# A change to a kernel

A Trainium2 kernel in raw Bass. Each change is traced through the code before it is run; then its result is given, and at the end why.

## The inputs

From the reference program:

~~~python
D_MODEL = 2048
BATCH = 1
SEQ = 512
DEPTH = 2
CHUNK = 64
HEAD_DIM = 64
D_MIX = D_MODEL
A_HEADS = (D_MIX // 2) // HEAD_DIM
A_WIDTH = A_HEADS * HEAD_DIM
A_LEFT_CHUNKS = 8
A_BAND = (A_LEFT_CHUNKS + 1) * CHUNK
MAX_REL_DIST = 128
B_HEADS = (D_MIX - A_WIDTH) // HEAD_DIM
B_WIDTH = B_HEADS * HEAD_DIM
B_KV_HEADS = max(1, B_HEADS // 8)
B_KV_WIDTH = B_KV_HEADS * HEAD_DIM
B_WINDOW = 128
B_BAND_CHUNKS = max(1, B_WINDOW // CHUNK)
B_BAND = B_BAND_CHUNKS * CHUNK
ROPE_THETA = 10000.0
EPS = 1e-6
NEG = -1e30
COL_SIZES = [A_WIDTH, A_WIDTH, A_WIDTH, A_WIDTH, B_WIDTH, B_KV_WIDTH, B_KV_WIDTH, B_WIDTH]
D_IN = sum(COL_SIZES)
SPLITS = [int(v) for v in np.cumsum(COL_SIZES)[:-1]]
kernel_name = "hybrid_chunked_relbias_swa_sink_gated"
_drawn_inputs = setup_inputs
def setup_inputs(seed: int = 0) -> dict:
    key = jax.random.key(seed)
    ks = jax.random.split(key, 8)
    x = jax.random.normal(ks[0], (BATCH, SEQ, D_MODEL), jnp.float32)
    norm_g = 1.0 + 0.02 * jax.random.normal(ks[1], (DEPTH, D_MODEL), jnp.float32)
    w_in = jax.random.normal(ks[2], (DEPTH, D_MODEL, D_IN), jnp.float32) * (D_MODEL ** -0.5)
    a_rel_bias = 0.1 * jax.random.normal(ks[3], (DEPTH, A_HEADS, 2 * MAX_REL_DIST + 1), jnp.float32)
    b_sinks = 0.5 * jax.random.normal(ks[4], (DEPTH, B_HEADS), jnp.float32)
    w_out = jax.random.normal(ks[5], (DEPTH, D_MIX, D_MODEL), jnp.float32) * (D_MIX ** -0.5)
    final_norm_g = 1.0 + 0.02 * jax.random.normal(ks[6], (D_MODEL,), jnp.float32)
    return {"x": x, "norm_g": norm_g, "w_in": w_in, "a_rel_bias": a_rel_bias,
            "b_sinks": b_sinks, "w_out": w_out, "final_norm_g": final_norm_g}
def setup_inputs(seed=0):
    import zlib
    import numpy as np
    out = dict(_drawn_inputs(seed))
    spreads = {}
    factors = {'norm_g': 8.0, 'a_rel_bias': 8.0, 'b_sinks': 8.0, 'final_norm_g': 2.79}
    for name, (base, spread) in spreads.items():
        noise = np.random.default_rng([zlib.crc32(name.encode()), seed]).standard_normal(out[name].shape)
        drawn = base * np.exp(spread * noise) if base else spread * noise
        out[name] = __import__('jax').numpy.asarray(drawn.astype(out[name].dtype))
    for name, factor in factors.items():
        out[name] = (out[name] * factor).astype(out[name].dtype)
    return out
~~~

## The kernel

This version passes the check below. Parts that the changes do not touch are left out, as marked.

~~~python
from contextlib import ExitStack
import numpy as np
import concourse.bass as bass
from concourse import mybir
F32 = mybir.dt.float32
F32R = mybir.dt.float32r
ALU = mybir.AluOpType
ACT = mybir.ActivationFunctionType
P = 128
SEQ = 512
D_MODEL = 2048
DEPTH = 2
# ... lines 13 to 25 left out
PAIRS = A_WIDTH // P
PTS = 4
# ... lines 28 to 37 left out
V_LAYER = PAIRS + 1
ROPES = PAIRS + 1
# ... lines 40 to 42 left out
SUM_END = (OUT_TILES // 2, OUT_TILES // 2 - 1)
SUM_K = 5
CHUNKS = (("s", 0), ("s", 1), ("s", 2), ("s", 3), ("s", 4), ("p", 0), ("p", 1), ("p", 2))
BLOCKS = 7 * P
PLAIN = 4 * P
N_PLAIN = KT // 2 - SUM_K
SUM_PLACES = 3
SUM_TURNS = tuple(len(range(p, SUM_K, SUM_PLACES)) for p in range(SUM_PLACES))
PLAIN_FIRST = (SUM_PLACES * BLOCKS, SUM_PLACES * BLOCKS + PLAIN, SUM_PLACES * BLOCKS - PLAIN)
W11, W12, S3, W22, S1, S2, S4 = range(7)
# ... lines 53 to 59 stand in the diff
IN_FIRST = (0, PLAIN, PLAIN + BLOCKS, PLAIN + 2 * BLOCKS, PLAIN + 3 * BLOCKS)
IN_TURNS = (1, 2, 2, 2, 1)
HI_AHEAD = 3
LO_AHEAD = 2
# ... lines 64 to 69 stand in the diff
PV_A = (8, 14)
HALF_OUT_AT = (8, 14)
SUM_HALVES_AT = (12, 15)
TANH_AT, TURN_V_AT, GATE_AT = 3, 4, 5
HI_Q_AT, LO_Q_AT, HI_K_AT, LO_K_AT = 11, 12, 12, 13
SCORES_B = (2, 5, 8, 11, 15, 18, 21, 24, 28, 31, 34, 37, 41, 44, 47, 50)
TURN_AT = 3
VALUES_AT = 5
TILES_B = (("q", 2), ("q", 3), ("g", 0), ("q", 4), ("q", 5), ("g", 1), ("q", 6), ("q", 7),
           ("g", 2), ("g", 3), ("g", 4), ("g", 5), ("g", 6), ("g", 7))
# ... lines 80 to 92 left out
def trunk(nc, xT, w, rb, sinks, gains, cos, sin, eye, flip, ext, xs, ys, out):
    with ExitStack() as ctx:
# ... lines 95 to 98 left out
        def sem(name):
            return ctx.enter_context(nc.semaphore(name))
# ... lines 101 to 113 left out
        k_st = sb("k_st", [P, 2, 2, SEQ], F32R)
# ... lines 115 to 151 left out
        k_hi2, k_lo2 = k_st[:, 0, :, :], k_st[:, 1, :, :]
# ... lines 153 to 179 left out
        h_sum_lo = sem("h_sum_lo")
# ... lines 181 to 194 left out
        nsink_set = sem("nsink_set")
        acc_done = [sem("acc_done0"), sem("acc_done1")]
        ms_done = sem("ms_done")
        sqrt_done = sem("sqrt_done")
        root_done = sem("root_done")
        spread_done = sem("spread_done")
        rstd_done = sem("rstd_done")
        tanh_done = sem("tanh_done")
        gate_done = sem("gate_done")
        q_hi_done = sem("q_hi_done")
# ... lines 205 to 210 stand in the diff
        v_turned = sem("v_turned")
        v_hi_done = sem("v_hi_done")
        v_done = sem("v_done")
        strips_in = sem("strips_in")
        s_done = sem("s_done")
        biased = sem("biased")
        low_biased = sem("low_biased")
        exp_done = sem("exp_done")
        den_done = sem("den_done")
        rden_done = sem("rden_done")
# ... lines 221 to 256 left out
        def pair_a(L, a):
            return L * (2 * PAIRS) + a
# ... lines 259 to 278 left out
        def chunk(c):
            return slice(c * KC * P, (c + 1) * KC * P)
        def att_a(L, a):
            return pair_a(L, a), L * V_LAYER + a, step_a(L, a)
        def xy_tile(j):
            if isinstance(j, int):
                return xy[:, j, :]
            return xy[:, bass.ds(j, 1), :].rearrange("p o s -> p (o s)")
        def turned_views(pt, ps, e):
            i = e % QT
            first = pt[:, i * P:(i + 1) * P]
            dst = bass.AP(tensor=first.tensor, offset=first.offset,
                          ap=[list(first.ap[0]), [PT_STEP, i + 1], [1, P]])
# ... lines 292 to 299 left out
        def turned_b(n):
            return [(keys, slice(j0 * 256, (j0 + nj) * 256)) for j0, nj, keys in runs(n)]
# ... lines 302 to 310 left out
        def tokens(h):
            return slice(h * SEQ // 2, (h + 1) * SEQ // 2)
# ... lines 313 to 317 left out
        k_f = k_st[:, :, :, :].rearrange("p a h c -> p (a h c)")
        def nth(L, o):
            return sum(SUM_END[l] - SUM_FIRST for l in range(L)) + o - SUM_FIRST
        def place(i):
            kind, n = CHUNKS[i]
            if kind == "s":
                return slice(n % SUM_PLACES * BLOCKS, (n % SUM_PLACES + 1) * BLOCKS)
            return slice(PLAIN_FIRST[n], PLAIN_FIRST[n] + PLAIN)
        def block_of(buf, n, b):
            first = n % SUM_PLACES * BLOCKS + b * P
            return buf[:, first:first + P]
        def y_sum(part, j):
# ... lines 330 to 333 left out
            first = (2048 if i == 3 else 0) + (part * 2 + r) * SEQ
            return buf[:, first:first + SEQ]
# ... lines 336 to 346 left out
        def in_place(i):
            kind, n = IN_CHUNKS[i]
            first = IN_FIRST[IN_PLACE[i]]
            return slice(first, first + (BLOCKS if kind == "s" else PLAIN))
        def in_block(buf, i, b):
            first = IN_FIRST[IN_PLACE[i]] + b * P
            return buf[:, first:first + P]
# ... lines 354 to 358 left out
        def in_passed(eng, L, u, j):
            half, i = divmod(j, 8)
            if i == 7:
                eng.wait_ge(proj_done, tile0(L) + (u * 4) + (2 * half + 3))
            else:
                eng.wait_ge(in_done, L * (IN_PAIRS * 7 + PTS - 1) + (u * 14 + (half * 7 + i + PTS - 14)))
# ... lines 365 to 384 left out
        def carry_wait(eng):
            eng.sem_inc(carried, 1)
        @block.sync
        def _(sp):
# ... lines 389 to 397 left out
            def swap(L, r, tile, src):
                sp.wait_ge(proj_free, tile + 1)
                carry_wait(sp)
                if r:
                    sp.wait_ge(rope_done, L * ROPES + r)
                    carry_wait(sp)
                for i in range(4):
                    sp.dma_start(t_sw[32 * i:32 * i + 32, :], src[32 * (i ^ 1):32 * (i ^ 1) + 32, :]).then_inc(swapped, 16)
            def load_residual(L, j, par):
                with sp.If(L < 1):
                    rows = xT[:, j, :] if isinstance(j, int) else xT[:, bass.ds(j, 1), :].rearrange("p o s -> p (o s)")
# ... lines 409 to 422 left out
            def load_place(l, o, i, lows):
# ... lines 424 to 426 left out
                first = place(i).start
                t, q = divmod(c if kind == "s" else SUM_K + c, PTS)
                sp.dma_start(raw_f[:, first:first + PLAIN], w[n + t][:, q * PLAIN:(q + 1) * PLAIN]
                             ).then_inc((sum_in[c % SUM_PLACES] if kind == "s" else plain_in[c]), 16)
            def load_out(l):
                exchange(l, 1)
                for o in range(SUM_FIRST, SUM_END[l]):
# ... lines 434 to 439 left out
                    for par in range(2):
                        sp.sem_inc(w_in[par], 16)
# ... lines 442 to 453 left out
                else:
                    exchange(l, OUT_TILES // 2 - 1)
            def load_in(T, L, u, j):
                T = T + u * 4
                i = j % 8
                kind, c = IN_CHUNKS[i]
                t, q = divmod(c if kind == "s" else IN_SUM_K + c, PTS)
                first = in_place(i).start
                rows = w_v[bass.ds((T + (j // 8 * 2 + t)) * P, P), q * PLAIN:(q + 1) * PLAIN]
# ... lines 463 to 468 stand in the diff
                sp.dma_start(ys[bass.ds(a * P, P), :], xy[:, Y_STAGE, :]).then_inc(y_kept, 16)
            def load_chunk(n, c):
                sp.dma_start(w_raw[:, n % 2, chunk(c)], w[n][:, chunk(c)]).then_inc(w_first[n][c], 16)
            def load_x(c):
                k, n = X_FIRST[c], X_TILES[c]
                sp.dma_start(xy[:, k:k + n, :], xT[:, k:k + n, :]).then_inc(x_in[c], 16)
            sp.sem_inc(y_kept, 16)
            for c in range(PTS):
                pieces = [i for i in range(len(X_TILES)) if X_FIRST[i] // KC == c]
# ... lines 478 to 490 left out
            for c in range(PTS):
                sp.wait_ge(w_lo_done, c + 1)
                load_chunk(2, c)
            with sp.Fori(0, DEPTH) as L:
                T = tile0(L)
                with sp.If(L > 0):
                    prefetch(T, 0)
                prefetch(T, 1)
                for j in range(4):
# ... lines 500 to 505 stand in the diff
                    for j in range(Y_BEHIND, Y_BEHIND + 16):
# ... lines 507 to 512 stand in the diff
                for j in range(Y_BEHIND, 16):
                    load_in(T, L, PAIRS - 1, j)
                for par in range(2):
                    sp.sem_inc(w_in[par], 32)
                for s in range(2):
# ... lines 518 to 528 stand in the diff
                for s in range(4):
                    prefetch(T + A_SLOTS, s)
                    if s > 0:
                        swap(L, s - 1, T + (A_SLOTS + s - 1), t_q if s == 2 else t_k)
                for s in range(len(TILES_B)):
                    prefetch(T + (A_SLOTS + 4), s)
                    if s > 0 and TILES_B[s - 1][0] == "q":
                        b = TILES_B[s - 1][1]
                        swap(L, b + 1, queries_tile(T, b), t_queries(b))
                sp.wait_ge(q_done, pair_b(L, PAIRS))
                carry_wait(sp)
                with sp.If(L > 0):
                    sp.wait_ge(x_stored, 16 * OUT_TILES)
                for s in range(2):
# ... lines 543 to 545 left out
                carry_wait(sp)
# ... lines 547 to 559 left out
        def _(pe):
# ... lines 561 to 580 left out
                if count is not None:
                    mm.then_inc(count, 1)
            def wait_bank(T, s):
                pe.wait_ge(proj_free, T + (s - 1))
            def turn_v(v):
                pe.wait_ge(proj_free, v)
                for t in range(QT):
                    mm = pe.transpose(ps_o[0][:, t * P:(t + 1) * P], t_v[:, t * P:(t + 1) * P], eye_sb[:, :])
                mm.then_inc(v_turned, 1)
            def scores_a(g, v, e0, e):
# ... lines 591 to 597 stand in the diff
                dst = score_bank(e)[:, 0:n]
                qs = q_st[:, h, i * P:(i + 1) * P]
                if i == 0:
                    both = score_bank(e)[:, 0:2 * P].rearrange("p (w c) -> p w c", w=2)
                    pe.matmul(both, qs, k_st[:, :, h, 0:P], start=True, stop=True).then_inc(s_done, 1)
                    return
                pe.matmul(dst, qs, k_hi2[:, h, 0:n], start=True, stop=False)
                pe.matmul(dst, qs, k_lo2[:, h, 0:n], start=False, stop=True).then_inc(s_done, 1)
            def turn_a(e0, e):
                i = e % QT
# ... lines 608 to 618 left out
                    pe.wait_ge(o_sum, g * 2 + 1)
                pe.wait_ge(pt_done, e0 + (h + 1) * QT)
                for kt in range(QT):
                    for part in (pt_hi, pt_lo):
                        mm = pe.matmul(ps_o[0][:, kt * P:SEQ], a_v[:, kt, h * P:(h + 1) * P],
                                       part[:, kt * (PT_STEP + P):kt * PT_STEP + SEQ],
                                       start=(kt == 0 and part is pt_hi), stop=(kt == QT - 1 and part is pt_lo))
                mm.then_inc(o_done, 1)
            def scores_b(L, n):
                D = n // E_B
                if n % E_B == 0:
                    pe.wait_ge(q_done, pair_b(L, 2 * D + 2))
                if n == 0:
                    pe.wait_ge(k_done, L * V_LAYER + V_LAYER)
                pe.wait_ge(biased, step_b(L, n))
                for j, c, keys in blocks(n):
                    for r in range(2):
                        dst = ps_s[j][:, r * 256:(r + 1) * 256].rearrange("p (w c) -> p w c", w=2)[:, :, 0:keys]
                        mm = pe.matmul(dst, q_b[:, r, c, :, :].rearrange("p h c -> p (h c)"),
                                       k_st[:, :, D // 2, (c + 1) * CHUNK - keys:(c + 1) * CHUNK], start=True, stop=True,
                                       skip_group_check=True)
                mm.then_inc(s_done, 1)
            def turn_b(L, n):
                pe.wait_ge(normed, step_b(L, n) + 1)
                pe.wait_ge(pt_done, step_b(L, n) - 1)
                for j, c, keys in blocks(n):
                    for r in range(2):
# ... lines 646 to 648 left out
            def values_b(L, n):
                kv = n // E_B // 2
                if n == 0:
                    pe.wait_ge(v_done, L * V_LAYER + V_LAYER)
# ... lines 653 to 662 left out
            def attend(att, p):
                g, v, e0 = att
# ... lines 665 to 677 left out
            def unit(T, att):
                for s in range(4):
                    if s > 1:
                        wait_bank(T, s)
                    for pt in range(PTS):
                        p = s * PTS + pt
                        attend(att, p)
# ... lines 685 to 687 left out
            def sum_products_in(L, pair, i, n):
# ... lines 689 to 695 left out
                pe.wait_ge(h_sum_lo, (L * IN_SUM_K + H_ORDER.index(n) + 1) * 2)
# ... lines 697 to 700 left out
                for dst, b, hi, lo in products:
                    first = n == 0 and b in (W11, S1)
                    last = n == IN_SUM_K - 1 and dst not in (c11, c12, c21)
                    wh = in_block(hi_f, i, b)
                    pe.matmul(dst, wh, hi, start=first, stop=False, skip_group_check=True)
# ... lines 706 to 708 left out
            def plain_products_in(pair, i, j):
                (c1, c2), _ = in_banks(pair)
                first = in_place(i).start
                for r, dst in enumerate((c1[:, :], c2[:, :])):
                    for k in range(2):
                        row = 2 * IN_SUM_K + 2 * j + k
                        cols = slice(first + (2 * r + k) * P, first + (2 * r + k + 1) * P)
                        last = j == KT // 2 - IN_SUM_K - 1 and k == 1
# ... lines 717 to 723 left out
            def unit_sums(T, L, u, att):
                for p in range(16):
                    attend(att, p)
                    if p == TURN_V_AT:
                        turn_v(T)
                    i = p % 8
                    kind, n = IN_CHUNKS[i]
                    q = pair_in(L, u, p)
                    if i == 0:
                        pe.wait_ge(in_summed, q * 4 + 4)
                    if i == 1:
                        pe.wait_ge(rows_added, q * 2 + (2 * L + 2))
                    pe.wait_ge(w_lo_done, T * PTS + (p + 1))
                    if kind == "s":
                        sum_products_in(L, p // 8, i, n)
                    else:
                        plain_products_in(p // 8, i, n)
# ... lines 741 to 783 left out
            def sum_products(L, o, n):
# ... lines 785 to 795 left out
                for dst, b, hi, lo in products:
                    first = n == 0 and b in (W11, W12, W22, S1)
                    wh = block_of(hi_f, n, b)
                    mm = pe.matmul(dst, wh, hi, start=first, stop=False, skip_group_check=True)
# ... lines 800 to 803 left out
            def plain_products(L, o, i, j):
                (c1, c2), _ = sum_banks(o)
                first = place(i).start
                for r, dst in enumerate((c1[:, :], c2[:, :])):
                    for k in range(2):
                        row = 2 * SUM_K + 2 * j + k
                        cols = slice(first + (2 * r + k) * P, first + (2 * r + k + 1) * P)
# ... lines 811 to 836 left out
            pe.sem_inc(proj_done, 1)
            pe.sem_inc(rows_done, PTS - 1)
# ... lines 839 to 841 left out
            for L in range(DEPTH):
# ... lines 843 to 855 left out
                with pe.Fori(1, PAIRS) as u:
                    unit_sums(T + u * 4, L, u, att_a(L, u - 1))
                pe.wait_ge(in_summed, (L + 1) * (IN_PAIRS * 4) + 4)
                unit(T + A_SLOTS, att_a(L, PAIRS - 1))
# ... lines 860 to 887 left out
        def _(act):
# ... lines 889 to 908 left out
            def hi_q(src_ready, g):
                src_ready()
                for h in range(2):
                    rows = slice(64 * h, 64 * h + 64)
                    dst = q_st[rows, h, :].rearrange("p (t c) -> p t c", t=QT)
                    src = t_q[rows, :].rearrange("p (t c) -> p t c", t=QT)
                    last = copy(dst, src[:, :, ::-1], scale=SCALE)
                last.then_inc(q_hi_done, 1)
            def hi_q_b(L, b, t):
                act.wait_ge(rope_done, L * ROPES + (b + 2))
                for h in range(2):
# ... lines 920 to 929 stand in the diff
                if e == QT:
                    act.wait_ge(o_done, g * 2 + 1)
                act.wait_ge(turned, e0 + (e + 1))
                dst, src = turned_views(pt_hi, ps_t[0], e)
                copy(dst, src).then_inc(pt_hi_done, 1)
            def hi_p_b(L, n):
                act.wait_ge(turned, step_b(L, n) + 1)
                for keys, cols in turned_b(n):
                    last = copy(pt_b[0][0:keys, n % 2, cols], ps_t[n % 2][0:keys, cols])
                last.then_inc(pt_hi_done, 1)
# ... lines 940 to 948 left out
            def softmax_b(L, n, other):
# ... lines 950 to 953 left out
                other()
# ... lines 955 to 968 left out
            def half_out_b(L, n):
                act.wait_ge(o_done, out_b(L, n) + 1)
                for h in range(2):
                    last = copy(t_halves(n, slice(64 * h, 64 * h + 64)), out_cols(n, slice(64 - 64 * h, P - 64 * h), h))
# ... lines 973 to 976 left out
            def attend(att, p, tile, other=lambda: None):
                g, v, e0 = att
# ... lines 979 to 982 left out
                if p not in TURN_A:
                    other()
                if p in SCORES_A:
                    exp_a(e0, SCORES_A.index(p))
                if p in TURN_A:
                    other()
                if p in HALF_OUT_AT:
                    half_out(g, HALF_OUT_AT.index(p), tile)
            def attend_b(L, point, other=lambda: None):
# ... lines 992 to 996 left out
                for n in scores:
                    softmax_b(L, n, other)
                if not scores:
                    other()
            def square(L, j, half, par):
                act.wait_ge(x_ready, L * KT + (j + 1))
                act.wait_ge(acc_done[par], L * (KT // 2 - par) + half)
                nc.scalar.activation(sq[par], xy_tile(j), ACT.Square).then_inc(sq_done, 1)
            def scale_h(L, first, last):
                if first == 0:
                    act.wait_ge(h_lo_done, L * KT + KT)
                    if L > 0:
                        act.wait_ge(x_stored, 16 * OUT_TILES)
                for k in h_tiles()[first:last]:
                    nc.scalar.activation(xy[:, k, :], xy[:, k, :], ACT.Copy,
                                         scale=gain_sb[:, L * KT + k:L * KT + k + 1]).then_inc(h_scaled, 1)
            def hi_h_sums(L, m):
                if m == 0:
# ... lines 1015 to 1021 stand in the diff
                for n in range(first, last):
                    act.wait_ge(y_summed, (L * SUM_K + n + 1) * 4)
                    for j in (2 * n, 2 * n + 1):
                        copy(y_sum(0, j), xy[:, j, :]).then_inc(y_sum_hi, 1)
            def hi_place(l, o, i):
                kind, n = CHUNKS[i]
                if kind == "s":
                    act.wait_ge(w_summed, (nth(l, o) * SUM_K + n + 1) * 4)
                else:
                    act.wait_ge(plain_in[n], (nth(l, o) + 1) * 16)
# ... lines 1032 to 1062 left out
            def hi_in(T, L, u, j):
                i = j % 8
                kind, n = IN_CHUNKS[i]
                if kind == "s":
                    act.wait_ge(in_wsum, (pair_in(L, u, j) * IN_SUM_K + (n + 1)) * 4)
                else:
                    act.wait_ge(in_raw[IN_PLACE[i]], raw_count(L, u, j))
                in_passed(act, L, u, j - 4)
                copy(hi_f[:, in_place(i)], raw_f[:, in_place(i)]).then_inc(w_hi_done, 1)
            def hi_next(T, L, c):
                if c == 0:
                    act.wait_ge(w_in[0], T * 8 + 16)
                in_passed(act, L, PAIRS - 1, 12 + c)
                copy(w_hi[:, 0, chunk(c)], w_raw[:, 0, chunk(c)]).then_inc(w_hi_done, 1)
            def copy_p1(L, u, p):
                q = pair_in(L, u, p)
# ... lines 1079 to 1088 stand in the diff
                    if p == HALF_OUT_AT[0]:
                        act.wait_ge(h_sum_lo, (L + 1) * (2 * IN_SUM_K))
# ... lines 1091 to 1096 stand in the diff
                        hi_v_a(att[1])
                    if p % 8 == SUM_AT:
                        copy_p1(L, u, p)
                    if p == HI_Q_AT:
                        hi_q(lambda: act.wait_ge(proj_free, T + 1), g)
                    if p == HI_K_AT:
                        hi_k(lambda: act.wait_ge(proj_free, T + 2))
            def unit(T, L, att, nxt):
                hi_next(T, L, PTS - 1)
                for s in range(4):
                    for pt in range(PTS):
                        p = s * PTS + pt
                        attend(att, p, PAIRS - 1, lambda: split_w(T, s + 1, pt))
                        if p == TANH_AT:
                            gate(T - 2, t_gate)
                        if p == TURN_V_AT:
                            hi_v_a(att[1])
                        duties(T, L, p, nxt)
            def duties(T, L, p, nxt):
                kind, g = nxt
                if kind == "a_first":
                    if p == 12:
                        hi_q(lambda: act.wait_ge(proj_free, T + 1), g)
# ... lines 1120 to 1126 stand in the diff
                for point in points:
                    if point == 0:
                        hi_q_b(L, 1, t_k)
                    attend_b(L, point, lambda: split(point))
                    if point == 1:
                        hi_v_b(L * V_LAYER + PAIRS)
                    if point in Q_AT:
                        for i in range(2):
                            hi_q_b(L, Q_AT.index(point) * 2 + 2 + i, t_queries(i))
                    if point and point % PTS == 0:
# ... lines 1137 to 1159 left out
            for L in range(DEPTH):
                T = tile0(L)
                load_table(1)
                for c in range(PTS):
# ... lines 1164 to 1169 left out
                    for k in range(c * KC, (c + 1) * KC):
                        if L < 1:
                            if k in X_FIRST:
                                act.wait_ge(x_in[X_FIRST.index(k)], 16)
                                act.sem_inc(x_ready, X_TILES[X_FIRST.index(k)])
# ... lines 1175 to 1186 left out
                act.sem_inc(w_hi_done, PTS)
# ... lines 1188 to 1200 left out
                for s in (2, 3):
                    for pt in range(PTS):
                        p = s * PTS + pt
                        if p == 2 * PTS + 2:
                            root(L)
                        if s == 2:
                            split_w(T, 3, pt)
                        if p in SCALE_AT:
                            scale_h(L, *SCALE_AT[p])
                        if p in H_SUMS_AT:
                            hi_h_sums(L, H_SUMS_AT.index(p))
# ... lines 1212 to 1220 stand in the diff
                parts = (part_done, L * (PTS - 1))
                def hi_y(k):
                    if k == 0:
                        act.wait_ge(y_back, 16 * (L + 1))
                    if k % KC == 0 and k // KC < PTS - 1:
                        act.wait_ge(rows[0], rows[1] + (k // KC + 1))
                    if k == KT - KC:
                        act.wait_ge(proj_done, O + 1)
                    if k in (0, KT - 2, KT - 1):
                        act.wait_ge(y_done, pair_b(L, PAIRS - 1) + {0: -1, KT - 2: 0, KT - 1: 1}[k])
                    copy(act_hi[:, k, :], xy[:, k, :]).then_inc(y_hi_done, 1)
                def hi_ys(first, last):
                    for k in range(first, last):
# ... lines 1234 to 1265 left out
                carry_wait(act)
# ... lines 1267 to 1292 left out
        def _(dve):
# ... lines 1294 to 1306 left out
            def lo_q(g):
                dve.wait_ge(q_hi_done, g + 1)
                for h in range(2):
                    own, other = slice(64 * h, 64 * h + 64), slice(64 - 64 * h, 128 - 64 * h)
                    dst = q_st[other, h, :].rearrange("p (t c) -> p t c", t=QT)
                    hi = q_st[own, h, :].bitcast(F32).rearrange("p (t c) -> p t c", t=QT)
                    src = t_q[own, :].rearrange("p (t c) -> p t c", t=QT)
                    last = low(dst, src[:, :, ::-1], hi, SCALE)
                last.then_inc(q_done, 1)
            def lo_q_b(L, b, t):
                dve.wait_ge(q_hi_done, pair_b(L, b) + 1)
                for h in range(2):
                    own, other = slice(64 * h, 64 * h + 64), slice(64 - 64 * h, 128 - 64 * h)
# ... lines 1320 to 1330 stand in the diff
                dve.wait_ge(v_hi_done, v + 1)
                low(a_v[:, :, 64:192].rearrange("p t (r c) -> p t r c", r=2),
                    ps_o[0][:, :].rearrange("p (t r c) -> p t r c", t=QT, r=2),
                    v_st[:, 0:1024].bitcast(F32).rearrange("p (t r c) -> p t r c", t=QT, c=64)[:, :, 0::3, :]
                    ).then_inc(v_done, 1)
            def lo_v_b(v):
                dve.wait_ge(v_hi_done, v + 1)
                src = ps_o[0][:, :].rearrange("p (t g c) -> p g t c", t=QT, g=2)
                hi = v_own[:, :, :, 0:64].bitcast(F32)
                low(v_own[:, :, :, 64:P], src, hi)
                low(v_shift[64:P, :, 1:QT, 64:P], src[0:64, :, 1:QT, :], hi[0:64, :, 1:QT, :])
                low(v_shift[0:64, :, 1:QT, 64:P], src[64:P, :, 0:QT - 1, :], hi[64:P, :, 0:QT - 1, :]).then_inc(v_done, 1)
            def bias_a(v, i0, e0, e):
# ... lines 1344 to 1348 left out
                carry_wait(dve)
                bias = strips[:, e // QT, SEQ - n:SEQ]
                if e % QT == 0:
# ... lines 1352 to 1354 left out
                    carry_wait(dve)
# ... lines 1356 to 1360 left out
            def bias_b(L, n):
# ... lines 1362 to 1364 left out
                carry_wait(dve)
# ... lines 1366 to 1376 left out
            def normalise_b(L, n):
# ... lines 1378 to 1383 left out
                for j0, nj, keys in runs(n):
                    rows = probs[:, n % 2, j0 * 256:(j0 + nj) * 256].rearrange("p (b c) -> p b c", c=P)[:, :, 0:keys]
                    first = rden[:, n % 2, j0 * 2:(j0 + nj) * 2]
                    inverse = bass.AP(tensor=first.tensor, offset=first.offset,
                                      ap=[list(first.ap[0]), [1, nj * 2], [0, keys]])
                    last = nc.vector.tensor_tensor(rows, rows, inverse, ALU.mult)
# ... lines 1390 to 1404 left out
            def sum_halves_b(L, n):
                dve.wait_ge(o_half, out_b(L, n) + 1)
                D, e = divmod(n, E_B)
                for h in range(2):
                    rows = slice(64 * h, 64 * h + 64)
                    y = xy[rows, PAIRS + 2 * D:PAIRS + 2 * D + 2, e * P:(e + 1) * P].rearrange("p r (j c) -> p r j c", j=2)
                    last = nc.vector.tensor_tensor(y, out_cols(n, rows, h), t_halves(n, rows), ALU.add)
                last.then_inc(o_sum, 1)
            def sum_halves(g, h, tile):
                dve.wait_ge(o_half, g * 2 + (h + 1))
                rows = slice(64 * h, 64 * h + 64)
                nc.vector.tensor_tensor(xy[rows, tile, :], ps_o[0][rows, :], xy[rows, tile, :], ALU.add).then_inc(o_sum, 1)
            def xy_rows(rows, j):
                if isinstance(j, int):
# ... lines 1419 to 1437 left out
            def attend(att, p, L, ab, tile, other=lambda: None):
                g, v, e0 = att
                if p in SCORES_A:
                    bias_a(v, L * PAIRS + ab, e0, SCORES_A.index(p))
                other()
# ... lines 1443 to 1460 left out
            def duties(T, L, p, nxt):
                kind, g, v = nxt
                if kind == "a_first":
# ... lines 1464 to 1466 left out
                        take(T, 1, t_k, ps=ps_o[1])
                    if p == 13:
                        lo_q(g)
                        lo_k(v)
                    if p == 14:
                        take(T, 2, t_graw, 0.5, ps=ps_o[0])
                if kind == "b":
                    if p == 4:
                        take(T, 0, t_k)
# ... lines 1476 to 1482 stand in the diff
                    if p == 13:
                        lo_q_b(L, 0, t_q)
            def lo_in(T, j):
                dve.wait_ge(w_hi_done, T * PTS + (j + 1))
                i = j % 8
                low(lo_f[:, in_place(i)], raw_f[:, in_place(i)], hi_f[:, in_place(i)].bitcast(F32)).then_inc(w_lo_done, 1)
            def lo_next(T, c):
                dve.wait_ge(w_hi_done, T * PTS + (c + 1))
                low(w_lo[:, 0, chunk(c)], w_raw[:, 0, chunk(c)], w_hi[:, 0, chunk(c)].bitcast(F32)).then_inc(w_lo_done, 1)
# ... lines 1492 to 1518 left out
            def unit_sums(T, L, u, att, ab, g, v, first=False, last=False):
                for p in range(16):
                    def other():
                        if last and p + LO_AHEAD >= 16:
                            lo_next(tile0(L) + A_SLOTS, p + LO_AHEAD - 16)
                        else:
                            lo_in(T, p + LO_AHEAD)
                    if p == 0 and not first:
                        take_pair(T - 4, L, u - 1, 1, GATES_VALUES)
                    if p == 8:
                        take_pair(T, L, u, 0, QUERIES_KEYS)
                    attend(att, p, L, ab, Y_STAGE, other)
                    if p == 0 and not first:
# ... lines 1532 to 1539 stand in the diff
                        gate(att[0])
                    if p % 8 == SUM_AT:
                        sum_of_products_in(L, u, p)
                    if p == LO_Q_AT:
                        lo_q(g)
                    if p == LO_K_AT:
                        lo_k(v)
            def sum_last_h(L):
                n = H_ORDER[0]
                dve.wait_ge(h_scaled, L * (2 * IN_SUM_K) + 2)
# ... lines 1550 to 1558 left out
            def lo_h_sums(L, m):
                if m == 0:
                    dve.wait_ge(presum, L * 2 + 2)
                for i in (2 * m, 2 * m + 1):
                    j = h_tiles()[i]
                    dve.wait_ge(h_sum_hi, L * (2 * IN_SUM_K) + (i + 1))
                    low(h_sum(1, j), xy[:, j, :], h_sum(0, j).bitcast(F32)).then_inc(h_sum_lo, 1)
            def unit(T, L, att, ab, nxt):
                for c in range(LO_AHEAD, PTS - 1):
                    lo_next(T, c)
                for s in range(4):
                    for pt in range(PTS):
                        p = s * PTS + pt
                        def other():
# ... lines 1573 to 1578 left out
                        attend(att, p, L, ab, ab, other)
                        if p == 0:
                            scale_pair(L, PAIRS - 1, 1, GATES_VALUES)
                        if p == TURN_V_AT:
                            lo_v_a(att[1])
                        if p == GATE_AT:
                            gate(att[0])
                        duties(T, L, p, nxt)
                split_w(T, 4, PTS - 1)
            def phase_b(L, T, points, split):
                B = T + (A_SLOTS + 4)
                for point in points:
# ... lines 1591 to 1603 left out
                    if point == 1:
                        lo_v_b(L * V_LAYER + PAIRS)
# ... lines 1606 to 1614 left out
            def residual(L, j, half, par, n):
                dve.wait_ge(proj_done, n + 2)
                dve.wait_ge(res_in[par], (L * (OUT_TILES // 2) + half) * 16 + 16)
# ... lines 1618 to 1620 left out
                dve.sem_inc(proj_free, 1)
# ... lines 1622 to 1664 left out
            def add_products(l, o):
# ... lines 1666 to 1670 left out
                dve.sem_inc(proj_free, 2)
# ... lines 1672 to 1728 left out
            def sum_odd(L, j, half, src=sq[1], count=None):
                dve.wait_ge(sq_done, L * KT + (j + 1) if count is None else count)
                if isinstance(half, int) and half == 0:
                    nc.vector.tensor_copy(acc[1], src).then_inc(acc_done[1], 1)
                else:
                    dve.wait_ge(acc_done[1], L * (KT // 2 - 1) + half)
                    nc.vector.tensor_tensor(acc[1], acc[1], src, ALU.add).then_inc(acc_done[1], 1)
            def invert_root(L):
                dve.wait_ge(sqrt_done, L + 1)
                nc.vector.reciprocal(r_cols[:, :], r_cols[:, :]).then_inc(root_done, 1)
# ... lines 1739 to 1742 left out
            dve.sem_inc(in_summed, 4)
# ... lines 1744 to 1747 left out
            for L in range(DEPTH):
# ... lines 1749 to 1765 left out
                dve.sem_inc(w_lo_done, PTS)
# ... lines 1767 to 1770 left out
                    nc.vector.tensor_copy(ext_sb[:, 0:EXT - REL], far).then_inc(ext_made, 1)
                for pt in range(PTS - 1):
                    split_w(T, 2, pt)
                if L < 1:
                    sums_even_first((0, 2))
                split_w(T, 2, PTS - 1)
                if L < 1:
                    sums_even_first(range(4, KT, 2))
                for s in (2, 3):
                    for pt in range(PTS):
# ... lines 1781 to 1786 stand in the diff
                        if s == 2:
                            split_w(T, 3, pt)
                        elif pt > PTS - 1 - LO_AHEAD:
# ... lines 1790 to 1803 stand in the diff
                    dve.wait_ge(nsink_set, 1)
                if L > 0:
                    nc.vector.memset(strips[64:P, :, SEQ - CHUNK:SEQ], NEG).then_inc(strips_set, 1)
                    dve.wait_ge(strips_set, 1)
                    dve.wait_ge(x_stored, 16 * OUT_TILES)
                    carry_wait(dve)
                unit_sums(T + 4, L, 1, att_a(L, 0), 0, pair_a(L, 1), L * V_LAYER + 1, first=True)
                with dve.Fori(2, PAIRS - 1) as u:
                    unit_sums(T + u * 4, L, u, att_a(L, u - 1), u - 1, pair_a(L, u), L * V_LAYER + u)
                u = PAIRS - 1
                unit_sums(T + u * 4, L, u, att_a(L, u - 1), u - 1, pair_a(L, u), L * V_LAYER + u, last=True)
                unit(T + A_SLOTS, L, att_a(L, PAIRS - 1), PAIRS - 1, ("b", None, None))
                O = T + IN_TILES
                def lo_ys(first, last):
                    for k in range(first, last):
# ... lines 1819 to 1854 left out
                carry_wait(dve)
# ... lines 1856 to 1902 left out
        def _(pool):
            def sum_even(L, j, half, src=sq[0], count=None):
                pool.wait_ge(sq_done, L * KT + (j + 1) if count is None else count)
                if isinstance(half, int) and half == 0:
                    carry_wait(pool)
                    nc.gpsimd.tensor_copy(acc[0], src).then_inc(acc_done[0], 1)
                else:
                    pool.wait_ge(acc_done[0], L * (KT // 2) + half)
                    nc.gpsimd.tensor_tensor(acc[0], acc[0], src, ALU.add).then_inc(acc_done[0], 1)
            def rope(n, src, L, i):
                r = L * ROPES + i
                pool.wait_ge(proj_free, n + 1)
                if i:
                    pool.wait_ge(rope_done, r)
# ... lines 1917 to 1920 left out
                nc.gpsimd.tensor_tensor(src, t_cos, t_sw, ALU.add).then_inc(rope_done, 1)
            def sum_h(L, m):
                n = H_ORDER[m]
                pool.wait_ge(h_scaled, L * (2 * IN_SUM_K) + (2 * m + 2))
                y11, y12 = left_right(xy[:, 2 * n, :])
                y21, y22 = left_right(xy[:, 2 * n + 1, :])
                done = L * (4 * IN_SUM_K - 4) + (m - 1) * 4
# ... lines 1928 to 1934 left out
            def sum_w_in(L, u, j):
                i = j % 8
                n = IN_CHUNKS[i][1]
                done = pair_in(L, u, j) * (4 * IN_SUM_K) + n * 4
# ... lines 1939 to 1949 left out
            with pool.Fori(0, DEPTH) as L:
                for m in range(1, IN_SUM_K):
                    sum_h(L, m)
                with pool.Fori(1, PAIRS) as u:
# ... lines 1954 to 1958 left out
                carry_wait(pool)
# ... lines 1960 to 1965 left out
                with pool.Fori(1, OUT_TILES // 2 - 1) as o:
# ... lines 1967 to 2028 left out
~~~

## The check

Each version is built for the chip and then run in the instruction-level simulator with its race detector on. The run must end, and the outputs must be finite and agree with the reference within bounds. A version can fail by a data race, a semaphore race, a deadlock, NaN or inf, wrong values, a read of memory that it has not written, or a refusal by the build. The simulator fills memory that was never written with NaN and refuses most reads of bytes that still belong to an earlier tile.

## Change 1, to the kernel above

~~~diff
--- before.py
+++ after.py
@@ -53,7 +53,8 @@
 IN_SUM_K = 5
 IN_CHUNKS = (("p", 0), ("s", 0), ("s", 1), ("s", 2), ("s", 3), ("s", 4), ("p", 1), ("p", 2))
 H_ORDER = (4, 0, 1, 2, 3)
-H_SUMS_AT = (10, 11, 12, 14, 15)
+H_SUMS_AT = (10, 11, 13, 14)
+H_SUMS_AFTER = {1: 1, 3: 2, 4: 4}
 SCALE_AT = {8: (0, 5), 9: (5, 7), 10: (7, 2 * IN_SUM_K)}
 IN_PAIRS = 2 * (PAIRS - 1)
 IN_PLACE = (0, 1, 2, 3, 4, 1, 2, 3)
@@ -64,6 +65,7 @@
 Y_STAGE = 6
 Y_BEHIND = 7
 STRIPS_BEHIND = 17
+KEYS_BEHIND = 20
 SUM_AT = 6
 SCORES_A = (0, 1, 3, 4, 6, 7, 9, 10)
 TURN_A = (2, 4, 5, 6, 8, 9, 11, 12)
@@ -205,6 +207,7 @@
         q_done = sem("q_done")
         k_hi_done = sem("k_hi_done")
         k_done = sem("k_done")
+        k_copied = sem("k_copied")
         swapped = sem("swapped")
         rope_cos = sem("rope_cos")
         rope_done = sem("rope_done")
@@ -463,6 +466,12 @@
                 sp.wait_ge(w_lo_done, T * PTS + (j - 3))
                 carry_wait(sp)
                 sp.dma_start(raw_f[:, first:first + PLAIN], rows).then_inc(in_raw[IN_PLACE[i]], 16)
+            def copy_k(v):
+                sp.wait_ge(k_done, v + 1)
+                carry_wait(sp)
+                for h in range(2):
+                    own, other = slice(64 * h, 64 * h + 64), slice(64 - 64 * h, P - 64 * h)
+                    sp.dma_start(k_st[other, :, h, :].bitcast(F32), k_st[own, :, h, :].bitcast(F32)).then_inc(k_copied, 16)
             def keep_y(L, a):
                 sp.wait_ge(y_done, pair_a(L, a) + 1)
                 carry_wait(sp)
@@ -500,6 +509,7 @@
                     load_in(T, L, 1, j)
                 sp.wait_ge(ext_out, 16)
                 load_strips(L, 0)
+                copy_k(L * V_LAYER)
                 for j in range(4, Y_BEHIND):
                     load_in(T, L, 1, j)
                 with sp.Fori(1, PAIRS - 1) as u:
@@ -507,6 +517,8 @@
                         load_in(T, L, u, j)
                         if j == STRIPS_BEHIND:
                             load_strips(L, u)
+                        if j == KEYS_BEHIND:
+                            copy_k(L * V_LAYER + u)
                     for par in range(2):
                         sp.sem_inc(w_in[par], 32)
                     keep_y(L, u - 1)
@@ -518,11 +530,14 @@
                     sp.wait_ge(w_lo_done, (T + A_SLOTS) * PTS + (s - 1))
                     sp.dma_start(w_raw[:, s, :], w_v[bass.ds(T * P + (A_SLOTS + s) * P, P), :]).then_inc(w_in[s], 16)
                 load_strips(L, PAIRS - 1)
+                copy_k(L * V_LAYER + (PAIRS - 1))
                 sp.wait_ge(proj_done, T + A_SLOTS)
                 carry_wait(sp)
                 for dst, src in ((cos_sb, cos), (sin_sb, sin)):
                     sp.dma_start(dst[:, :], src).then_inc(tables_in, 16)
                 sp.wait_ge(proj_done, T + (A_SLOTS + 1))
+                carry_wait(sp)
+                sp.sem_inc(k_copied, 32)
                 sp.wait_ge(y_kept, L * (16 * (PAIRS - 2)) + 16 * (PAIRS - 1))
                 carry_wait(sp)
                 sp.dma_start(xy[:, 0:PAIRS - 2, :], ys.rearrange("(t p) c -> p t c", p=P)).then_inc(y_back, 16)
@@ -591,7 +606,7 @@
                 h, i = divmod(e, QT)
                 if e == 0:
                     pe.wait_ge(q_done, g + 1)
-                    pe.wait_ge(k_done, v + 1)
+                    pe.wait_ge(k_copied, (v + 1) * 32)
                 if e >= 2:
                     pe.wait_ge(biased, e0 + (e - 1))
                 n = (i + 1) * P
@@ -920,10 +935,10 @@
                     rows = slice(64 * h, 64 * h + 64)
                     last = copy(q_b[rows, b % 2, :, h, :], t[rows, :].rearrange("p (n c) -> p n c", c=CHUNK), scale=SCALE)
                 last.then_inc(q_hi_done, 1)
-            def hi_k(src_ready):
+            def hi_k(src_ready, halves=lambda h: (h,)):
                 src_ready()
                 for h in range(2):
-                    for half in range(2):
+                    for half in halves(h):
                         last = copy(k_hi2[64 * half:64 * half + 64, h, :], t_k[64 * h:64 * h + 64, :])
                 last.then_inc(k_hi_done, 1)
             def hi_p(g, e0, e):
@@ -1015,7 +1030,8 @@
                     act.wait_ge(last_summed, (L + 1) * 4)
                 else:
                     act.wait_ge(h_summed, (L * (IN_SUM_K - 1) + m) * 4)
-                    act.wait_ge(h_sum_lo, (L * IN_SUM_K + m) * 2)
+                if m in H_SUMS_AFTER:
+                    act.wait_ge(h_sum_lo, (L * IN_SUM_K + H_SUMS_AFTER[m]) * 2)
                 for j in h_tiles()[2 * m:2 * m + 2]:
                     copy(h_sum(0, j), xy[:, j, :]).then_inc(h_sum_hi, 1)
             def hi_y_sums(L, first, last):
@@ -1079,10 +1095,10 @@
                 in_passed(act, L, u, p // 8 * 8 + 5)
                 act.wait_ge(rows_added, q * 2 + (2 * L + 2))
                 copy(in_w1[:, 0:SEQ // 2], in_banks(p // 8)[1][0][:, 0:SEQ // 2]).then_inc(in_copied, 1)
-            def unit_sums(T, L, u, att, g):
+            def unit_sums(T, L, u, att, g, first=False, last=False):
                 for p in range(16):
                     def other():
-                        if isinstance(u, int) and p + HI_AHEAD >= 16:
+                        if last and p + HI_AHEAD >= 16:
                             hi_next(tile0(L) + A_SLOTS, L, p + HI_AHEAD - 16)
                         else:
                             hi_in(T, L, u, p + HI_AHEAD)
@@ -1091,6 +1107,8 @@
                         act.wait_ge(y_kept, L * (16 * (PAIRS - 2)) + u * 16)
                         carry_wait(act)
                     attend(att, p, Y_STAGE, other)
+                    if p == 1 and first:
+                        hi_h_sums(L, IN_SUM_K - 1)
                     if p == TANH_AT:
                         gate(T - 2, t_gate)
                     if p == TURN_V_AT:
@@ -1120,7 +1138,7 @@
                         hi_k(lambda: act.wait_ge(proj_free, T + 2))
                 if kind == "b":
                     if p == 11:
-                        hi_k(lambda: act.wait_ge(rope_done, L * ROPES + 1))
+                        hi_k(lambda: act.wait_ge(rope_done, L * ROPES + 1), lambda h: range(2))
                     if p == 12:
                         hi_q_b(L, 0, t_q)
             def phase_b(L, T, points, split):
@@ -1212,9 +1230,10 @@
                         if s == 3 and pt > 0:
                             hi_in(T, L, 1, pt - 1)
                         duties(T, L, p, ("a_first", pair_a(L, 0)))
-                with act.Fori(1, PAIRS - 1) as u:
+                unit_sums(T + 4, L, 1, att_a(L, 0), pair_a(L, 1), first=True)
+                with act.Fori(2, PAIRS - 1) as u:
                     unit_sums(T + u * 4, L, u, att_a(L, u - 1), pair_a(L, u))
-                unit_sums(T + (PAIRS - 1) * 4, L, PAIRS - 1, att_a(L, PAIRS - 2), pair_a(L, PAIRS - 1))
+                unit_sums(T + (PAIRS - 1) * 4, L, PAIRS - 1, att_a(L, PAIRS - 2), pair_a(L, PAIRS - 1), last=True)
                 unit(T + A_SLOTS, L, att_a(L, PAIRS - 1), ("b", None))
                 O = T + IN_TILES
                 rows = (rows_done, L * ROWS_LAYER + (PTS - 1))
@@ -1320,11 +1339,11 @@
                     last = low(q_b[other, b % 2, :, h, :], t[own, :].rearrange("p (n c) -> p n c", c=CHUNK),
                                q_b[own, b % 2, :, h, :].bitcast(F32), SCALE)
                 last.then_inc(q_done, 1)
-            def lo_k(v):
+            def lo_k(v, halves=lambda h: (h,)):
                 dve.wait_ge(k_hi_done, v + 1)
                 for h in range(2):
                     own = slice(64 * h, 64 * h + 64)
-                    for half in range(2):
+                    for half in halves(h):
                         last = low(k_lo2[64 * half:64 * half + 64, h, :], t_k[own, :], k_hi2[own, h, :].bitcast(F32))
                 last.then_inc(k_done, 1)
             def lo_v_a(v):
@@ -1476,7 +1495,7 @@
                     if p == 8:
                         take(T, 1, t_q)
                     if p == 12:
-                        lo_k(L * V_LAYER + PAIRS)
+                        lo_k(L * V_LAYER + PAIRS, lambda h: range(2))
                     if p == 12:
                         dve.wait_ge(k_done, L * V_LAYER + V_LAYER)
                         take(T, 2, t_k)
@@ -1532,8 +1551,8 @@
                         scale_pair(L, u - 1, 1, GATES_VALUES)
                     if p == 8:
                         scale_pair(L, u, 0, QUERIES_KEYS)
-                    if p == 0 and first:
-                        lo_h_sums(L, IN_SUM_K - 1)
+                    if p < 2 and first:
+                        lo_h_sums(L, p + 3)
                     if p == TURN_V_AT:
                         lo_v_a(att[1])
                     if p == GATE_AT:
@@ -1781,6 +1800,8 @@
                         p = s * PTS + pt
                         if p == 2 * PTS + 1:
                             presum_squares(L)
+                        if p == 2 * PTS + 2:
+                            invert_root(L)
                         if p == 3 * PTS:
                             take_rstd(L)
                         duties(T, L, p, ("a_first", pair_a(L, 0), L * V_LAYER))
@@ -1790,14 +1811,13 @@
                             lo_in(T + 4, pt - (PTS - LO_AHEAD))
                         if p == 9:
                             sum_last_h(L)
-                        if p == 2 * PTS + 2:
-                            invert_root(L)
-                        if p in H_SUMS_AT[:-1]:
+                        if p in H_SUMS_AT[:2]:
                             lo_h_sums(L, H_SUMS_AT.index(p))
                 dve.wait_ge(k_done, L * V_LAYER + 1)
                 take(T, 3, t_v, ps=ps_t[1])
                 dve.wait_ge(proj_free, T + 4)
                 dve.sem_inc(rows_added, 2)
+                lo_h_sums(L, 2)
                 if L < 1:
                     dve.wait_ge(const_in, 16 * N_CONST)
                     nc.vector.tensor_scalar(nsink[:, :], psink[:, :], -1.0, None, ALU.mult).then_inc(nsink_set, 1)
~~~

### Trace

1. Hunks in order.
   - `H_SUMS_AT` shrinks to (10, 11, 13, 14) and `H_SUMS_AFTER` is new. `KEYS_BEHIND = 20` and semaphore `k_copied` are new.
   - `copy_k(v)` issues two DMAs inside `k_st`, 16 each on `k_copied`. It is called for pair 0, at j == 20 of each trip u, and for the last pair.
   - `sp.sem_inc(k_copied, 32)` follows the wait on `proj_done`.
   - `scores_a` waits on `k_copied` instead of `k_done`.
   - `hi_k`/`lo_k` write only the own half unless `halves` says both; phase B passes both.
   - `hi_h_sums` and `lo_h_sums` move; ACT's first trip is unrolled; `invert_root` moves ahead of `duties`.

2. Bytes of `k_st`. With `halves(h) = (h,)`, ACT writes `k_hi2` rows 0-63 for h=0 and rows 64-127 for h=1; DVE writes `k_lo2` likewise. `copy_k` has own = 0:64, other = 64:128 for h=0, and the reverse for h=1, over both parts. Together all 128 rows of both parts and both h are written. The DMA slices partitions in dim 0 only, and both sides are F32 views. Are any score bytes unwritten? No: `k_st[:, :, h, 0:P]` is covered.

3. Total per layer. PAIRS = 8, so V_LAYER = 9. Copies: pair 0, u = 1..6, pair 7, giving 8 × 32 = 256. The direct increment adds 32, giving 288 = 9 × 32. Layer 1, pair 0 waits for (9+1)·32 = 320 = 288 + 32. The counts agree.

4. Can the old contents be overwritten too early? ACT calls `hi_k` at p = 13, after `exp_a` of e = 7 at p = 10, which depends on PE's last score of the previous pair. DVE's `lo_k` waits for `k_hi_done`, and SP waits for `k_done`. The previous scores in turn waited for the full `k_copied` count, so the earlier copy has finished reading its source. This chain holds for v = 1..7 as long as each `k_copied` wait really means its own two DMAs.

5. SP order for deadlock. Pair 0: `copy_k` stands after `load_in` j = 0..3. DVE reaches `lo_k` at p = 13 and before that needs no load past j = 3 of unit 1, so SP gets through. Middle trip: j = 20 needs `w_lo_done` 17 positions into unit u, that is `lo_in(16)` at DVE p = 14, after `lo_k` at p = 13, so `k_done` is already there. Last: `copy_k` follows the last loads and strips. No cycle here.

6. The h sums. ACT does m = 0, 1, 2, 3 at p = 10, 11, 13, 14 and m = 4 at p = 1 of unit 1. DVE does lo m = 0, 1 at 10, 11, m = 2 after the loop, m = 3 and 4 at p = 0 and 1. ACT m = 1 needs lo 0, m = 3 needs lo 1, m = 4 needs lo 3: each is earlier on DVE. PE at p = 1, 2, 3, 4, 5 needs n = 0, 1, 2, 3, 4, indices 1, 2, 3, 4, 0; the latest is lo 4 at DVE p = 1, wanted at PE p = 4. DVE's lo 4 needs ACT's m = 4 at p = 1, which follows exp 1, which needs PE's score at p = 1 only. No cycle. The h_sum buffer's lines are left out, so aliasing behind the dropped waits cannot be traced.

7. ACT unrolling. `hi_next` was chosen by `isinstance(u, int)`; with u = 1 now an int, that test would have misfired, but `last` replaces it and only the final call sets it. `invert_root` at p = 10 waits for `sqrt_done`; ACT runs `root(L)` at p = 10 ahead of its own `split_w`. Fine.

8. Now the direct increment. What does `sp.wait_ge(proj_done, T + (A_SLOTS + 1))` prove? PE starts with `pe.sem_inc(proj_done, 1)`, once, before the layer loop. Check of that offset: `in_passed` at i == 7 waits for tile0 + 4u + 3 after the first half, whose tiles are 4u and 4u+1: 4u+2 tiles plus 1. `hi_y` waits for `O + 1` before overwriting the last of `act_hi`: O tiles plus 1. So T + A_SLOTS + 1 means that T + A_SLOTS tiles are done, the last being tile T+A_SLOTS-1, the last tile of `unit_sums` for u = 7.

9. Where does PE wait for pair 7's keys? The u = 7 `unit_sums` carries `att_a(L, u - 1)`, pair 6. Pair 7 is attended in `unit(T + A_SLOTS, att_a(L, PAIRS - 1))`; e = 0 is at p = 0, inside tile T+A_SLOTS, whose completion would give T + A_SLOTS + 2. PE reaches `wait_ge(k_copied, (v + 1) * 32)` only after the `proj_done` value that SP waits for.

10. Numbers in layer 0. Before pair 7, `k_copied` is 7·32 = 224. SP issues `copy_k(7)`: up to +32 as its DMAs land. SP then waits for `proj_done` 33, issues the tables on `tables_in`, and adds 32 itself. PE waits for 256. Two contributions can meet it: the DMAs' 32, or SP's 32 with none of the DMAs landed, and mixtures too. Does SP wait for its DMAs first? Nothing between `copy_k` and `sem_inc` waits on `k_copied`, and `carry_wait` only increments `carried`. The Trainium skill's DMA page says that issuing does not order completion and only the full semaphore count shows that the data landed.

11. Could another wait on PE close it? `pe.wait_ge(in_summed, ...)` comes from DVE's product sums; `q_done` and `biased` come from DVE, and neither follows `k_copied`. The strips behind `biased` are another DMA, which orders nothing about the key copies. The hole stays; layer 1 repeats it at 512. On a passing schedule the copy, issued about two points earlier, may have landed, so values may be right; the ambiguity remains. If SP's increment wins, PE reads rows of `k_st` that the DMA is still writing.

12. Weighing. Coverage, counts, SP order and the h-sum order close. The one fault is pair 7's `k_copied` wait, which SP's unordered 32 can meet in place of the DMA increments. The forecast is a semaphore race, with a data race on `k_st` as its consequence; a deadlock is not expected.

Verdict before the run: it fails with a semaphore race (chance of passing: 17 in 100).

### Result

The version failed with a semaphore race.

~~~text
SemaphoreRace: SP (I-585) increments semaphore 170:k_copied from 256 to 288 and is not ordered after PE (I-2000)'s wait for it >= 256, which can be met by SP (I-575) (incremented it to 240), SP (I-576) (incremented it to 256) and also by this update: on hardware the wait may pass after either.
~~~

## Trying a fix

Step 10 found this. SP I-585 is the direct `sp.sem_inc(k_copied, 32)`, 256 to 288; PE I-2000 waits for 256; SP I-575 and I-576 are `copy_k(7)`'s DMAs, reaching 240 and 256. SP's increment must follow those counted increments, so SP needs its own wait for them.

~~~diff
--- before.py
+++ after.py
@@ -537,4 +537,5 @@
                     sp.dma_start(dst[:, :], src).then_inc(tables_in, 16)
                 sp.wait_ge(proj_done, T + (A_SLOTS + 1))
+                sp.wait_ge(k_copied, L * (V_LAYER * 32) + PAIRS * 32)
                 carry_wait(sp)
                 sp.sem_inc(k_copied, 32)
~~~

SP now waits for 256 in layer 0 and 544 in layer 1, the values PE awaits for pair 7, so its 32 comes after every increment that wait counts. The totals stay 288 and 576. No deadlock follows: both DMAs are already issued and need nothing later from SP. The remaining risk is a second fault hidden in layer 1, likely around the moved h sums, whose buffer lines are left out. Chance of passing: 85 in 100.

The patched version passed the check.

The run confirms that SP's wait removes the reported race; the patched version was not run on a chip. It cures the fault and keeps the whole change, but SP can no longer go on to `y_back` and `prefetch` before the two copies land. "must follow those counted increments" is too strict: following PE's wait is also safe. Below `sp.wait_ge(q_done, pair_b(L, PAIRS))` the increment would likely do so.

## Why change 1 failed

For a wait for at least a count, an increment that it did not count is safe when ordered after the wait or after the increments that the wait counted; this one was ordered after neither. The message states the race.

Before the change the scores waited on `k_done`, which only DVE's `lo_k` raises in the printed lines, phase B's call included, so the ninth contribution per layer was real work and no direct increment could stand in for it.

A chip could be harmed (not run): only a DMA's full count shows that its data landed, so PE could multiply key rows still being written.

The trace in hindsight. The forecast was right. Step 10 decided it, and the message bears out its counts. Step 8's reading of `proj_done` and step 9's place for pair 7 explain why nothing orders the increment after PE's wait.

Step 4 is false in "ACT calls `hi_k` at p = 13": `HI_K_AT` is 12, and `duties` also uses `p == 12`. That is still after the last `exp_a` at p = 10, so its conclusion stands.

Step 10 is false in its order "waits for `proj_done` 33, issues the tables": SP issues the tables after `sp.wait_ge(proj_done, T + A_SLOTS)`, and only then waits for one more and adds 32. Neither wait covers the key copies, so its conclusion stands. The number 33 rests on `A_SLOTS` and `tile0`, whose lines are left out. Step 11's "about two points earlier" is a guess. Its "layer 1 repeats it at 512" gives the count before pair 7's copy in that layer; the wait there asks for 544. The h_sum aliasing of step 6 stayed open; the patched version leaves those lines alone and passes the simulator.

To carry over. When a semaphore gets an increment that a wait on it does not count, but that could meet the wait, check that the increment is ordered after that wait, or after all the increments which that wait counts. Where those come from DMAs, having issued the DMAs first gives neither order, even on the engine that makes the increment.
